# A change to a kernel

A Trainium2 kernel in raw Bass. Each change is traced through the code before it is run; then its result is given, and at the end why.

## The inputs

From the reference program:

~~~python
D_MODEL = 1024
BATCH = 1
SEQ = 1024
DEPTH = 2
DEC_BATCH = 8
DEC_SEQ = 8
PAST_LEN = 8192
PAGE_SIZE = 128
N_EVEN = (DEPTH + 1) // 2
N_ODD = DEPTH // 2
HEAD_DIM = 64
SB_HEADS = 8
SB_WIDTH = SB_HEADS * HEAD_DIM
SB_BLOCK = 128
SSM_WIDTH = D_MODEL // 2
SSM_GROUP = 16
SSM_GROUPS = SSM_WIDTH // SSM_GROUP
SSM_STATE = 64
DIL_PATTERNS = ((128, 1), (512, 4), (2048, 16))
DIL_HEADS = 4
DIL_WIDTH = DIL_HEADS * HEAD_DIM
DIL_BLOCK = 128
ML_HEADS = 4
ML_HEAD_DIM = 128
ML_WIDTH = ML_HEADS * ML_HEAD_DIM
ML_CHUNK = 64
D_FF = 4 * D_MODEL
ROPE_THETA = 10000.0
LN_EPS = 1e-5
DN_ALPHA = (2 * DEPTH) ** 0.25
DN_BETA = (8 * DEPTH) ** -0.25
EVEN_IN = 3 * SB_WIDTH + SSM_WIDTH
EVEN_OUT = SB_WIDTH + SSM_WIDTH
ODD_IN = 3 * len(DIL_PATTERNS) * DIL_WIDTH + 4 * ML_WIDTH + 2 * ML_HEADS
ODD_OUT = DIL_WIDTH + ML_WIDTH
kernel_name = "hybrid_sb_s5_dilated_mlstm_step"
~~~

The reference program's inputs, by name, type and shape:

~~~text
x_prompt: float32 [1, 1024, 1024]
x_sample: float32 [8, 8, 1024]
cache_sb_kv: float32 [1, 640, 128, 2, 8, 64]
state_ssm: float32 [1, 8, 2, 32, 64]
cache_dil0_kv: float32 [1, 8, 128, 2, 4, 64]
cache_dil1_kv: float32 [1, 8, 512, 2, 4, 64]
cache_dil2_kv: float32 [1, 8, 2048, 2, 4, 64]
state_mlstm_c: float32 [1, 8, 4, 128, 128]
state_mlstm_n: float32 [1, 8, 4, 128]
state_mlstm_m: float32 [1, 8, 4]
page_table: int32 [8, 64]
w_in_even: float32 [1, 1024, 2048]
w_out_even: float32 [1, 1024, 1024]
sb_bias: float32 [1, 8]
ssm_lambda_re: float32 [1, 32, 64]
ssm_lambda_im: float32 [1, 32, 64]
ssm_log_dt: float32 [1, 32]
ssm_b_re: float32 [1, 32, 64, 16]
ssm_b_im: float32 [1, 32, 64, 16]
ssm_c_re: float32 [1, 32, 16, 64]
ssm_c_im: float32 [1, 32, 16, 64]
ssm_d: float32 [1, 32, 16]
ssm_w_glu: float32 [1, 512, 512]
w_in_odd: float32 [1, 1024, 4360]
w_out_odd: float32 [1, 768, 1024]
mlstm_b_if: float32 [1, 2, 4]
ln_mix_g: float32 [2, 1024]
ln_mix_b: float32 [2, 1024]
ln_ffn_g: float32 [2, 1024]
ln_ffn_b: float32 [2, 1024]
ffn_w1: float32 [2, 1024, 4096]
ffn_w2: float32 [2, 4096, 1024]
~~~

## The kernel

This version passes the check below. Parts that the changes do not touch are left out, as marked.

~~~python
from contextlib import ExitStack
import numpy as np
import concourse.bass as bass
import concourse.mybir as mybir
F32 = mybir.dt.float32
I32 = mybir.dt.int32
F32R = mybir.dt.float32r
ALU = mybir.AluOpType
ACT = mybir.ActivationFunctionType
AX = mybir.AxisListType
P = 128
SEQ = 1024
DB, DS = 8, 8
NSMP = DB * DS
NT = SEQ + NSMP
D = 1024
KD = D // P
TT = 9
NTP = TT * P
N_SLICES = [(0, 512), (512, 512), (1024, NSMP)]
EPS = 1e-5
ALPHA = 4 ** 0.25
# ... lines 23 to 27 left out
def rows_of(t):
    return P if t < TT - 1 else NSMP
# ... lines 30 to 33 left out
        self.nc, self.io, self.ctx = nc, io, ctx
# ... lines 35 to 47 left out
    def sem(self, name):
        self.sems.append(self.nc.alloc_semaphore(name))
        return self.sems[-1]
    def late_sem(self, name, value):
        sem = self.nc.alloc_semaphore(name)
# ... lines 53 to 64 left out
class Ahead:
    def __init__(self, K, name, shape, source, side="right", at=None):
        self.K, self.source, self.ctx = K, source, ExitStack()
# ... lines 68 to 71 left out
        self.ready = K.nc.alloc_semaphore(name + "_ld")
# ... lines 73 to 83 left out
    def __init__(self, eng, sem, base=0):
        self.eng, self.sem, self.n, self.base = eng, sem, 0, base
# ... lines 86 to 93 left out
def turn_and_project(K, T, xH, xL, qT_at, uT_at):
    nc, io = K.nc, K.io
    w_in = io["w_in_even"][0].rearrange("(k p) n -> p k n", p=P)
    RING, PIECES, NB = 4, 4, 6
    PK = KD // PIECES
    with ExitStack() as ctx:
# ... lines 100 to 108 left out
        banks = [ctx.enter_context(nc.psum_tensor(f"pe_b{i}", [P, 512], F32)) for i in range(NB)]
        turn_b = [ctx.enter_context(nc.psum_tensor(f"pe_t{i}", [P, 4, P], F32)) for i in range(2)]
        x_loaded, w_loaded = [K.sem(f"pe_x{i}") for i in range(RING)], [K.sem(f"pe_w{i}") for i in range(4)]
        ident_loaded, turned, x_high, x_low, padded = (K.sem("pe_" + n) for n in ("id", "trn", "xh", "xl", "pad"))
        w_high, w_low, done, v_stored, const_set = (K.sem("pe_" + n) for n in ("wh", "wl", "done", "vst", "const"))
# ... lines 114 to 131 left out
        def high_weights(a, s):
            a.wait_ge(w_loaded[HOME[s]], 16 * NTH[s])
            for n in range(PIECES):
                source, high, _ = w_parts(s, n)
                a.activation(high, source, ACT.Copy).then_inc(w_high, 1)
        def low_weights(v, s):
            for n in range(PIECES):
                source, high, low = w_parts(s, n)
# ... lines 140 to 146 left out
        def low_tile(v, t):
            r = rows_of(t)
            for h in range(2):
                f, cols = slice(4 * h, 4 * h + 4), slice(t * P, t * P + r)
                v.wait_ge(x_high, 2 * t + h + 1)
                v.tensor_tensor(xL[:, f, cols], turn_b[h][:, :, 0:r], xH[:, f, cols].bitcast(F32), ALU.subtract).then_inc(x_low, 1)
        def copy(eng, which, run, split_tile, split_weights):
# ... lines 154 to 157 left out
            for i, u in enumerate(units):
                s, kind, f, n0, nn = u
# ... lines 160 to 178 left out
        with nc.Block() as block:
# ... lines 180 to 240 left out
            def _(pe):
# ... lines 242 to 251 left out
                for i, u in enumerate(units):
                    s, kind, f, n0, nn = u
                    if kind == "v" and s == 0:
                        pe.wait_ge(x_low, 2 * f + 2)
# ... lines 256 to 268 left out
                    else:
                        for k in range(KD):
                            if i == begin[s] and k % PK == 0:
                                pe.wait_ge(w_low, PIECES * s + k // PK + 1)
# ... lines 273 to 278 left out
def stick_prompt(K, T, I, space):
    nc, io = K.nc, K.io
    NB = SEQ // P
# ... lines 282 to 292 left out
        loaded, cleared, logits, left, read, summed, weights, turned, out_done, out_copied, kept = (
            K.sem("sp_" + n) for n in ("ld", "clr", "lg", "left", "read", "sum", "w", "trn", "od", "oc", "kept"))
# ... lines 295 to 453 left out
        self.K = K
# ... lines 455 to 466 left out
        io = self.K.io
# ... lines 468 to 490 left out
    nc, io = K.nc, K.io
# ... lines 492 to 744 left out
        self.K = K
# ... lines 746 to 751 left out
        io, ld = self.K.io, self.loaded
        flat = lambda n: io[n][0].rearrange("g p -> (g p)").rearrange("(j p) -> p j", p=P)
        with self.K.nc.allow_non_contiguous_dma(reason="small"):
# ... lines 755 to 762 left out
class SpaceFactors:
    def __init__(self, K, I, ctx):
        self.K, self.I = K, I
# ... lines 766 to 788 left out
    def vector(self, v):
# ... lines 790 to 803 left out
        v.sem_inc(self.lrdt_set, 1)
# ... lines 805 to 819 left out
        v.sem_inc(self.red_set, 1)
# ... lines 821 to 883 left out
def state_space(K, T, I, F):
    nc, io = K.nc, K.io
    uT = T["uT"]
    K.sems.append(I.loaded)
    with ExitStack() as ctx:
# ... lines 889 to 909 left out
        banks = [ctx.enter_context(nc.psum_tensor(f"s5_b{i}", [P, 512], F32)) for i in range(8)]
# ... lines 911 to 917 left out
        with nc.Block() as block:
# ... lines 919 to 943 left out
            def _(a):
# ... lines 945 to 961 left out
                a.sem_inc(S["h0"], 1)
# ... lines 963 to 978 left out
            def _(v):
# ... lines 980 to 989 left out
                for r, (x, y, op, sem) in enumerate(((0, 1, ALU.subtract, S["wr"]), (1, 0, ALU.add, S["wi"]))):
# ... lines 991 to 994 left out
                    v.sem_inc(sem, 1)
                def output_weights():
# ... lines 997 to 1007 left out
                    v.sem_inc(S["ca"], 1)
# ... lines 1009 to 1033 left out
                def back(q):
# ... lines 1035 to 1046 left out
                    v.sem_inc(S["Hn"], 1)
# ... lines 1048 to 1054 left out
                def sample_finals():
# ... lines 1056 to 1067 left out
                    v.sem_inc(S["fin"], 1)
# ... lines 1069 to 1074 left out
                v.sem_inc(S["lastr"], 1)
# ... lines 1076 to 1078 left out
                v.tensor_copy(outp[:, :, :], banks[7][0:SJ, 0:2 * P].rearrange("p (r s) -> p r s", r=2)).then_inc(S["osem"], 1)
                for q in range(4):
                    v.wait_ge(S["fturn"], 2 + q)
                    v.tensor_copy(outs[:, 4 * q:4 * q + 4, :], banks[3 if q % 2 else 7][0:2 * DB, :].rearrange("p (j s) -> p j s", j=4)).then_inc(S["osem"], 1)
# ... lines 1083 to 1172 left out
def gate_and_project(K, T, ahead):
    nc, io = K.nc, K.io
    GATES = [(0, 1), (1, 2), (3, 3), (6, 2)]
    NG = len(GATES)
    with ExitStack() as ctx:
        sb = lambda name, shape: ctx.enter_context(nc.sbuf_tensor("gp_" + name, shape, F32))
        wg, sq, y = sb("wg", [P, 4, 512]), sb("sq", [P, 4, NT]), sb("y", [P, 4, NT])
        banks = [ctx.enter_context(nc.psum_tensor(f"gp_b{i}", [P, 512], F32)) for i in range(8)]
# ... lines 1181 to 1185 left out
        with nc.Block() as block:
# ... lines 1187 to 1214 left out
            def _(a):
# ... lines 1216 to 1219 left out
                for i, (s, f) in enumerate(units):
# ... lines 1221 to 1223 left out
                    a.activation(sq[:, f, tokens(s)], banks[i % 8][:, 0:GATES[s][1] * NC], ACT.Sigmoid).then_inc(gates, 1)
            @block.tensor
            def _(pe):
                pe.wait_ge(ld, 16)
                for i, (s, f) in enumerate(units):
# ... lines 1229 to 1232 left out
                    for k in range(4):
                        mm = pe.matmul(banks[i % 8][:, 0:GATES[s][1] * NC], wg[:, k, f * P:(f + 1) * P], y[:, k, tokens(s)],
                                       start=(k == 0), stop=(k == 3))
                    mm.then_inc(done, 1)
def project_and_norm(K, tag, weights, kt, residual, gain, bias, high_part, low, ahead, given=None, high_w=None):
    nc, io = K.nc, K.io
    LAG = 2
    with ExitStack() as ctx:
        sb = lambda name, shape: ctx.enter_context(nc.sbuf_tensor(f"{tag}_{name}", shape, F32))
        w = weights.w
        gb, given_gb = sb("gb", [P, 2, D]), sb("ggb", [P, 2, D]) if given else None
        stats, agg, std, rstd = sb("stats", [P, TT, 2, 6]), sb("agg", [P, TT, 2]), sb("std", [P, TT]), sb("rstd", [P, TT])
        out_b = [ctx.enter_context(nc.psum_tensor(f"{tag}_b{i}", [P, 512], F32)) for i in range(4)]
        turn_b = [ctx.enter_context(nc.psum_tensor(f"{tag}_t{i}", [P, 4, P], F32)) for i in range(4)]
        if high_w:
            low_w = nc.alloc_sbuf_tensor_at(tag + "_wl", [P, kt, D], F32R, offset=high_w.raw_at)
        x_high, x_split, w_high, w_split = (K.sem(f"{tag}_{n}") for n in ("xh", "xs", "wh", "ws"))
        given_loaded = K.sem(f"{tag}_gg")
        x_loaded = [K.sem(f"{tag}_x{t}") for t in range(TT)]
        gb_loaded, done, added, steps, agg_ready, std_ready = (K.sem(f"{tag}_{n}") for n in ("gb", "dn", "ad", "dve", "agg", "std"))
        centred, scaled, normed, turned, high, split = (K.sem(f"{tag}_{n}") for n in ("cen", "scl", "nrm", "trn", "high", "low"))
        with nc.Block() as block:
            @block.sync
            def _(sp):
# ... lines 1257 to 1260 left out
                    for n in range(2):
                        sp.dma_start(given_gb[:, n, :], given[n].partition_broadcast(P)).then_inc(given_loaded, 16)
                sp.dma_start(gb[:, 0, :], gain.partition_broadcast(P)).then_inc(gb_loaded, 16)
                sp.dma_start(gb[:, 1, :], bias.partition_broadcast(P)).then_inc(gb_loaded, 16)
# ... lines 1265 to 1270 stand in the diff
            def _(pe):
                def project(t):
                    r = rows_of(t)
                    for c in range(2):
                        u = 2 * t + c
                        if u >= 4:
                            pe.wait_ge(added, u - 3)
                        ts, cs = slice(t * P, t * P + r), slice(c * 512, (c + 1) * 512)
                        if high_w and c == 0:
                            pe.wait_ge(x_split, t + 1)
                        for k in range(kt):
                            if high_w is None:
                                mm = pe.matmul(out_b[u % 4][0:r, :], K.xT[:, k, ts], w[:, k, cs], start=(k == 0), stop=(k == kt - 1))
                                continue
                            if t == 0:
                                pe.wait_ge(w_split, c * kt + k + 1)
                            parts = (low[:, k, ts], high_w.part(k)[:, cs]), (high_part[:, k, ts], high_w.part(k)[:, cs]), (low[:, k, ts], low_w[:, k, cs])
                            for n, (x, wk) in enumerate(parts):
                                mm = pe.matmul(out_b[u % 4][0:r, :], x, wk, start=(k == 0 and n == 0), stop=(k == kt - 1 and n == 2))
                        mm.then_inc(done, 1)
                def turn(t):
                    r = rows_of(t)
                    pe.wait_ge(normed, t + 1)
                    for h in range(2):
                        u = 2 * t + h
                        if u >= 4:
                            pe.wait_ge(split, u - 3)
                        for c in range(4):
                            f = (4 * h + c) * P
                            mm = pe.transpose(turn_b[u % 4][:, c, 0:r], K.x[0:r, t, f:f + P], K.ident[0:r, 0:r])
# ... lines 1301 to 1311 stand in the diff
                def add(t):
                    r = rows_of(t)
                    v.wait_ge(x_loaded[t], 16)
                    if given:
# ... lines 1316 to 1319 left out
                    for c in range(2):
                        cols = slice(c * 512, (c + 1) * 512)
                        v.wait_ge(done, 2 * t + c + 1)
                        v.scalar_tensor_tensor(K.x[0:r, t, cols], K.x[0:r, t, cols], ALPHA, out_b[(2 * t + c) % 4][0:r, :],
                                               ALU.mult, ALU.add).then_inc(added, 1)
                        v.wait_ge(added, 2 * t + c + 1)
# ... lines 1326 to 1335 left out
                def add_bias(t):
# ... lines 1337 to 1339 left out
                    v.wait_ge(scaled, t + 1)
                    v.tensor_tensor(K.x[0:r, t, :], K.x[0:r, t, :], gb[0:r, 1, :], ALU.add).then_inc(normed, 1)
                def split_low(t):
                    r = rows_of(t)
                    for h in range(2):
                        v.wait_ge(high, 2 * t + h + 1)
                        f, cols = slice(4 * h, 4 * h + 4), slice(t * P, t * P + r)
                        v.tensor_tensor(low[:, f, cols], turn_b[(2 * t + h) % 4][:, :, 0:r], high_part[:, f, cols].bitcast(F32),
                                        ALU.subtract).then_inc(split, 1)
                def low_tile(t):
                    ts = slice(t * P, t * P + rows_of(t))
                    v.wait_ge(x_high, t + 1)
                    v.tensor_tensor(high_part[:, 0:kt, ts], K.xT[:, 0:kt, ts], low[:, 0:kt, ts].bitcast(F32), ALU.subtract).then_inc(x_split, 1)
                def low_weights(c):
                    for k in range(kt):
                        cs = slice(c * 512, (c + 1) * 512)
                        v.wait_ge(w_high, c * kt + k + 1)
                        v.tensor_tensor(low_w[:, k, cs], w[:, k, cs], high_w.part(k)[:, cs].bitcast(F32), ALU.subtract).then_inc(w_split, 1)
# ... lines 1358 to 1375 left out
            def _(g):
                g.wait_ge(gb_loaded, 32)
                for t in range(TT):
                    r = rows_of(t)
                    g.wait_ge(centred, t + 1)
                    g.tensor_tensor(K.x[0:r, t, :], K.x[0:r, t, :], gb[0:r, 0, :], ALU.mult).then_inc(scaled, 1)
            @block.scalar
            def _(a):
                def high_tile(t):
                    ts = slice(t * P, t * P + rows_of(t))
                    a.activation(low[:, 0:kt, ts], K.xT[:, 0:kt, ts], ACT.Copy).then_inc(x_high, 1)
                if high_w:
                    high_tile(0)
                    a.wait_ge(weights.ready, 16)
                    for c in range(2):
                        for k in range(kt):
                            a.activation(high_w.part(k)[:, c * 512:(c + 1) * 512], w[:, k, c * 512:(c + 1) * 512], ACT.Copy).then_inc(w_high, 1)
                    high_tile(1)
                for t in range(TT + LAG):
# ... lines 1395 to 1400 left out
                    if t >= LAG:
                        s = t - LAG
                        r = rows_of(s)
                        for h in range(2):
                            u = 2 * s + h
                            a.wait_ge(turned, u + 1)
                            if h == 0:
                                a.wait_ge(done, 2 * s + 2)
                            a.activation(high_part[:, 4 * h:4 * h + 4, s * P:s * P + r], turn_b[u % 4][:, :, 0:r], ACT.Copy).then_inc(high, 1)
# ... lines 1410 to 1422 stand in the diff
    with ExitStack() as ctx:
        sb = lambda name, shape, dt=F32: ctx.enter_context(nc.sbuf_tensor(f"{tag}_{name}", shape, dt))
        raw, loaded = first_w1.w, first_w1.ready
        turn = ahead is not None
        w1h = [first_w1.high, sb("w1h_1", [P, KD, FC], F32R)]
        w1l1_at = next_left(nc)
        w1l = [first_w1.low, sb("w1l_1", [P, KD, FC], F32R)]
        w2h, w2l = (sb(n, [P, KF, D], F32R) for n in ("w2h", "w2l"))
        last_w2h, last_w2l = (nc.alloc_sbuf_tensor_at(f"{tag}_last_{n}", [P, KF, D], F32R, offset=at)
                              for n, at in (("w2h", first_w1.high_at), ("w2l", first_w1.low_at)))
        h = sb("h", [P, HSLOTS, THIRDS[0][1]])
        stats, agg = sb("stats", [P, TT, 2, 6]), sb("agg", [P, TT, 2])
        std, rstd, shift = (sb(n, [P, TT]) for n in ("std", "rstd", "shift"))
        gcol = sb("gcol", [P, 2, KD])
# ... lines 1437 to 1442 stand in the diff
        gb_loaded, steps_done, agg_ready, std_ready, shift_ready, normed, scaled_up, biased, turned, turn_kept, stored, first_stored = (
# ... lines 1444 to 1450 stand in the diff
            else:
                eng.wait_ge(normed, t + 1)
        def turned_to(t, k):
            return K.xT[:, k, t * P:t * P + rows_of(t)]
        w1_high, w2_high, w1_split, w2_split = (K.sem(f"{tag}_{n}") for n in ("w1h", "w2h", "w1s", "w2s"))
        def steps(body, last):
            def run(eng):
                body(0, 0)
                with eng.Fori(0, NFC // 2 - 1) as i:
                    body(i, 1)
                    body(i, 2)
                body(NFC // 2 - 1, 1)
                if last:
                    last(NFC // 2 - 1, 2)
            return run
        count = lambda i, c, per, extra=0: i * (2 * per) + (c * per + extra)
        first = lambda i, c: isinstance(i, int) and i == 0 and c == 0
        final = lambda i, c: isinstance(i, int) and 2 * i + c == NFC - 1
        with nc.Block() as block:
            @block.sync
            def _(sp):
                def load_w1(i, c):
                    sp.dma_start(raw[:, :].rearrange("p (k n) -> p k n", k=KD), w1d[:, :, bass.ds(i * (2 * FC) + c * FC, FC)]).then_inc(loaded, 16)
                def load_w2(i, c):
                    sp.dma_start(raw[:, :].rearrange("p (f n) -> p f n", f=KF),
                                 w2d[bass.ds(i * 2 + c, 1)].rearrange("a p f n -> p (a f) n")).then_inc(loaded, 16)
                def body(i, c):
# ... lines 1478 to 1488 stand in the diff
                    load_w2(i, c - 1)
                if turn:
                    with nc.allow_non_contiguous_dma(reason="small"):
                        for n, src in enumerate((gain, bias)):
                            sp.dma_start(gcol[:, n, :], src.rearrange("(k p) -> p k", p=P), allow_slow_non_contiguous=True).then_inc(gb_loaded, 16)
                steps(body, last)(sp)
                if not turn:
                    sp.wait_ge(up, NFC * UP)
                    for n, src in enumerate((gain, bias)):
                        sp.dma_start(gb[:, n, :], src.partition_broadcast(P)).then_inc(gb_loaded, 16)
                for t in range(TT):
# ... lines 1500 to 1504 left out
                    if turn and t == 6:
                        sp.wait_ge(first_stored, 16 * 4)
                        sp.wait_ge(turned, 2 * 4)
                        ahead.start(sp)
# ... lines 1509 to 1511 left out
            def _(pe):
                def products(out, pairs):
                    parts = [p for (ah, al), (bh, bl) in pairs for p in ((ah, bh), (ah, bl), (al, bh))]
                    for n, (a, b) in enumerate(parts):
                        mm = pe.matmul(out, a, b, start=(n == 0), stop=(n == len(parts) - 1))
                    return mm
                def go_up(i, c):
# ... lines 1519 to 1530 stand in the diff
                    pe.wait_ge(h_split, count(i, c, UP, UP))
                    for u in range(DOWN):
                        ts, cs = slice(u // 2 * P, (u // 2 + 1) * P), slice(u % 2 * 512, (u % 2 + 1) * 512)
                        pe.wait_ge(added, count(i, c, DOWN, u + 1))
                        bank = dn_b[(c * DOWN + u) % 4]
                        if u < DOWN - 2:
                            mm = products(bank[:, :], [((hh[:, s, k, ts], hl[:, s, k, ts]), (w2h[:, k, cs], w2l[:, k, cs])) for k in range(KF)])
                        else:
                            for n, (k, w) in enumerate((k, w) for k in range(KF) for w in (w2h, w2l)):
                                mm = pe.matmul(bank[:, :], hh[:, s, k, ts], w[:, k, cs], start=(n == 0), stop=(n == 2 * KF - 1))
                        mm.then_inc(down, 1)
                def part_of_sum(u, s):
                    high_w, low_w = ((w2h, w2l), (last_w2h, last_w2l))[s]
                    ts, cs = slice(u // 2 * P, (u // 2 + 1) * P), slice(u % 2 * 512, (u % 2 + 1) * 512)
                    bank = dn_b[u % 4]
                    if u >= DOWN - 2 and s == 0:
                        pe.matmul(bank[0:NSMP, :], K.ident[NSMP:P, NSMP:P], K.x[NSMP:P, TT - 1, cs], start=True, stop=False)
                    for k in range(KF):
                        if u < DOWN - 2:
                            out, high, low = bank[:, :], hh[:, s, k, ts], hl[:, s, k, ts]
                        else:
                            out, high, low = bank[0:NSMP, :], hh[:, s, k, SEQ:NT], hh[:, s, k, NT:NTP]
# ... lines 1553 to 1556 left out
                def go_down_twice():
                    FIRST = 4
                    pe.wait_ge(w2_split, NFC - 1)
                    for u in range(FIRST):
                        pe.wait_ge(added, PAIR * DOWN + u + 1)
                        part_of_sum(u, 0)
                    pe.wait_ge(w2_split, NFC)
                    pe.wait_ge(h_split, NFC * UP)
                    for u in range(DOWN):
                        if u >= FIRST:
                            pe.wait_ge(added, PAIR * DOWN + u + 1)
# ... lines 1568 to 1591 left out
            def _(a):
                def high_w1(i, c, nth):
                    a.wait_ge(loaded, nth)
                    a.activation(flat(w1h[c % 2][:, :, :]), raw[:, :], ACT.Copy).then_inc(w1_high, 1)
                def high_w2(i, c, nth):
                    a.wait_ge(loaded, nth)
                    a.wait_ge(down, count(i, c, DOWN))
                    a.activation(flat(w2h[:, :, :]), raw[:, :], ACT.Copy).then_inc(w2_high, 1)
                def high_last_w2():
                    a.wait_ge(loaded, 32 * NFC)
# ... lines 1602 to 1625 stand in the diff
                steps(body, None)(a)
                def keep_turned(t):
                    r = rows_of(t)
                    for q in range(2 if t < LATE else 1):
                        n = 2 * t + q
                        a.wait_ge(turned, n + 1)
                        for f in range(4):
                            k = 4 * q + f
                            ins = a.activation(turned_to(t, k), up_b[n % 4][:, f * P:f * P + r], ACT.Identity,
# ... lines 1635 to 1645 left out
                            a.activation(K.x[0:r, t, :], K.x[0:r, t, :], ACT.Identity, bias=shift[0:r, t:t + 1],
                                         scale=rstd[0:r, t:t + 1]).then_inc(normed_late if turn else normed, 1)
                    if turn and t >= LAG:
                        keep_turned(t - LAG)
            @block.gpsimd
# ... lines 1651 to 1657 stand in the diff
                        if n0 + nn > SEQ:
                            ins = low(hh[:, c % 2, f, NT:NTP], SEQ, NT, n0)
                        ins.then_inc(h_split, 1)
                steps(body, None)(g)
# ... lines 1662 to 1671 left out
            def _(v):
                def low_last_w2():
                    v.wait_ge(w2_high, NFC)
                    v.tensor_tensor(flat(last_w2l[:, :, :]), raw[:, :], flat(last_w2h[:, :, :]).bitcast(F32), ALU.subtract).then_inc(w2_split, 1)
                def low_w(high_done, low, high, done, i, c):
                    v.wait_ge(high_done, count(i, c, 1, 1))
                    v.tensor_tensor(flat(low[:, :, :]), raw[:, :], flat(high[:, :, :]).bitcast(F32), ALU.subtract).then_inc(done, 1)
                def add(i, c, units):
                    for u in units:
                        t, r, cs = u // 2, rows_of(u // 2) if isinstance(i, int) and 2 * i + c == PAIR else P, slice(u % 2 * 512, (u % 2 + 1) * 512)
                        v.wait_ge(down, count(i, c, DOWN, u + 1))
                        if u == 0:
# ... lines 1684 to 1706 stand in the diff
                    low_w(w1_high, w1l[(c + 1) % 2], w1h[(c + 1) % 2], w1_split, i, c + 1)
                    add(i, c - 1, range(DOWN // 2, DOWN))
                def last(i, c):
                    for t in range(TT + 1):
# ... lines 1711 to 1721 left out
                def statistics(t):
                    r = rows_of(t)
                    for q in range(2):
                        v.wait_ge(added, 4 + PAIR * DOWN + 2 * t + q + 1)
# ... lines 1726 to 1761 left out
def dilated_project(K, G, g, weights, ahead):
    nc, io = K.nc, K.io
# ... lines 1764 to 1767 left out
    with ExitStack() as ctx:
# ... lines 1769 to 1779 left out
        ld, qk_done, v_done, products, rotated, v_copied, turned, copied, v_stored, q_kept = (
# ... lines 1781 to 1783 left out
        x_high, x_split, w_high, w_split, v_high, v_split = (K.sem(tag + n) for n in ("xh", "xs", "wh", "ws", "vh", "vs2"))
        given = lambda t: K.xT[:, :, SEQ:NT] if t == TT - 1 else K.xT[:, :, tile_tokens(g, t)]
        out_p, out_s = io[f"dil{g}_prompt"][0, 0].rearrange("t c h d -> t c (h d)"), io[f"dil{g}_sample"][0].rearrange("b s c h d -> (b s) c (h d)")
        def stores(t):
            if t == TT - 1:
                return [(slice(0, NSMP), out_s[:, :, :])]
            first = SEQ - min(window, SEQ)
# ... lines 1791 to 1798 left out
        with nc.Block() as block:
# ... lines 1800 to 1814 left out
            def _(pe):
                def project(t):
                    r = rows_of(t)
                    pe.wait_ge(x_split, t + 1)
                    if t >= 2:
                        pe.wait_ge(products, t - 1)
                    for k in range(KD):
                        if t == 0:
                            pe.wait_ge(w_split, k + 1)
                        high, low = xh[:, t % 2, k, 0:r], xl[:, t % 2, k, 0:r]
# ... lines 1825 to 1831 left out
                    for k in range(KD):
                        high, low = xh[:, t % 2, k, 0:r], xl[:, t % 2, k, 0:r]
# ... lines 1834 to 1850 left out
            def _(v):
                def low_tile(t):
                    r = rows_of(t)
                    v.wait_ge(x_high, t + 1)
                    v.tensor_tensor(xl[:, t % 2, :, 0:r], given(t), xh[:, t % 2, :, 0:r].bitcast(F32), ALU.subtract).then_inc(x_split, 1)
                low_tile(0)
                for k in range(KD):
                    v.wait_ge(w_high, k + 1)
# ... lines 1859 to 1863 left out
                for t in range(TT):
# ... lines 1865 to 1874 left out
                    ins.then_inc(products, 1)
            @block.gpsimd
            def _(p):
                for t in range(TT):
                    r = rows_of(t)
                    p.wait_ge(products, t + 1)
# ... lines 1881 to 1892 left out
            def _(a):
                def high_tile(t):
# ... lines 1895 to 1897 left out
                    a.activation(xh[:, t % 2, :, 0:r], given(t), ACT.Copy).then_inc(x_high, 1)
                high_tile(0)
                a.wait_ge(weights.ready, 16)
                for k in range(KD):
                    a.activation(wh[:, k, :], w[:, k, :], ACT.Copy).then_inc(w_high, 1)
# ... lines 1903 to 1915 left out
def dilated_both(K, G, g, weights, ahead):
    nc, io = K.nc, K.io
# ... lines 1918 to 1923 left out
    before = [tile_tokens(g - 1, t).start >= tile_step(g - 1) for t in range(NTL)]
    with ExitStack() as ctx:
        sb = lambda name, shape: ctx.enter_context(nc.sbuf_tensor(tag + name, shape, F32))
        ps = lambda name, shape: ctx.enter_context(nc.psum_tensor(f"{tag}ps_{name}", shape, F32))
# ... lines 1928 to 1940 left out
        ld, qk_done, v_done, products, rotated, v_copied, turned, copied, v_stored, q_kept = (
# ... lines 1942 to 1946 left out
        x_high, x_split, w_high, w_split = (K.sem(tag + n) for n in ("xh", "xs", "wh", "ws"))
# ... lines 1948 to 1950 left out
        def stores(t):
            if t == TT - 1:
                return [(slice(0, NSMP), out_s[:, :, :])]
            first = SEQ - min(window, SEQ)
# ... lines 1955 to 1962 left out
        with nc.Block() as block:
# ... lines 1964 to 1980 left out
            def _(pe):
                def project_qk(t):
                    r = rows_of(t)
                    if t >= 2:
                        pe.wait_ge(products, t - 1)
                    pe.wait_ge(x_split, t + 1)
                    for k in range(KD):
                        if t == 0:
                            pe.wait_ge(w_split, k + 1)
                        high, low = xh[t % 2][:, k, 0:r], xl[t % 2][:, k, 0:r]
# ... lines 1991 to 2060 left out
            def _(v):
                step = Chain(v, dv)
                def rope_products(t):
# ... lines 2064 to 2071 left out
                    ins.then_inc(products, 1)
                def centre(u):
# ... lines 2074 to 2083 left out
                    v.sem_inc(m_ready, 1)
# ... lines 2085 to 2096 left out
                def low_tile(t):
                    r = rows_of(t)
                    v.wait_ge(x_high, t + 1)
                    v.tensor_tensor(xl[t % 2][:, :, 0:r], given(t), xh[t % 2][:, :, 0:r].bitcast(F32), ALU.subtract).then_inc(x_split, 1)
                low_tile(0)
                for k in range(KD):
                    v.wait_ge(w_high, k + 1)
# ... lines 2104 to 2116 left out
            def _(p):
                for t in range(TT):
                    r = rows_of(t)
                    p.wait_ge(products, t + 1)
# ... lines 2121 to 2132 left out
            def _(a):
# ... lines 2134 to 2163 left out
                def high_tile(t):
# ... lines 2165 to 2167 left out
                    a.activation(xh[t % 2][:, :, 0:r], given(t), ACT.Copy).then_inc(x_high, 1)
                high_tile(0)
                a.wait_ge(weights.ready, 16)
                for k in range(KD):
                    a.activation(wh[:, k, :], w[:, k, :], ACT.Copy).then_inc(w_high, 1)
# ... lines 2173 to 2190 left out
def last_prompt_and_rows(K, G, weights):
    nc, io = K.nc, K.io
# ... lines 2193 to 2199 left out
    with ExitStack() as ctx:
        sb = lambda name, shape: ctx.enter_context(nc.sbuf_tensor(tag + name, shape, F32))
        ps = lambda name, shape: ctx.enter_context(nc.psum_tensor(f"{tag}ps_{name}", shape, F32))
# ... lines 2203 to 2207 left out
        banks = [ps(f"r{i}", [P, 512]) for i in range(4)]
# ... lines 2209 to 2217 left out
        gs, before, end_m, ends, one, m_out, wo = (row(n, [MH, NSMP]) for n in ("gs", "bf", "em", "ends", "one", "mo", "wo"))
# ... lines 2219 to 2223 left out
        with nc.Block() as block:
# ... lines 2225 to 2305 left out
            def _(v):
                mine, step = Chain(v, own), Chain(v, dv)
                def centre(u):
# ... lines 2309 to 2318 left out
                    v.sem_inc(m_ready, 1)
# ... lines 2320 to 2351 left out
                def ends_of_chunks():
# ... lines 2353 to 2356 left out
                    v.sem_inc(st, 1)
# ... lines 2358 to 2438 left out
def dilated_combine(K, tag, oT, lse, cT, slices):
    nc, io = K.nc, K.io
    ntok = cT.shape[2]
    with ExitStack() as ctx:
# ... lines 2443 to 2445 left out
        banks = [ctx.enter_context(nc.psum_tensor(f"{tag}b{i}", [P, 512], F32)) for i in range(6)]
# ... lines 2447 to 2450 left out
        with nc.Block() as block:
# ... lines 2452 to 2456 left out
            def _(v):
# ... lines 2458 to 2480 left out
                for i, (pair, n0, nn) in enumerate(units):
# ... lines 2482 to 2488 left out
                    v.sem_inc(us, 1)
# ... lines 2490 to 2521 left out
def mlstm_project(K, G, first_slab):
    nc, io = K.nc, K.io
# ... lines 2524 to 2529 left out
    for s, (kind, _, half) in enumerate(SLABS):
# ... lines 2531 to 2539 left out
    early = min(i for i, u in enumerate(units) if u[1] == "kn")
    keys_done = max(i for i, u in enumerate(units) if u[1] == "k") + 1
    NB = 4
# ... lines 2543 to 2551 left out
    with ExitStack() as ctx:
        sb = lambda name, shape: ctx.enter_context(nc.sbuf_tensor("mp_" + name, shape, F32))
        slab = [first_slab.w, sb("w1", [P, KD, MSLAB])]
        w_loaded = [first_slab.ready, K.sem("mp_w1l")]
        banks = [ctx.enter_context(nc.psum_tensor(f"mp_b{i}", [P, 512], F32)) for i in range(NB)]
# ... lines 2557 to 2581 left out
        q_out, mask_ld, mult, red, pv = (K.sem("mp_" + n) for n in ("qo", "mk", "mu", "red", "pv"))
        k_ld, v_ld, q_ld = ([K.sem(f"mp_{n}{i}") for i in range(2)] for n in ("kl", "vl", "ql"))
        raw, centred, exps, scaled, logs, lse_set, turned, l_turned, probs, lse_out, new_out, new_kept, fin, dv = (
            K.sem("mp_" + n) for n in ("raw", "cen", "exp", "scl", "log", "lse", "trn", "ltr", "prb", "lo", "no", "nk", "fin", "dv"))
        cleared, rows_ld, zeroed, masked, gathered = (K.sem("mp_" + n) for n in ("clr", "rld", "zero", "msk", "gat"))
        with nc.Block() as block:
# ... lines 2588 to 2632 left out
            def _(pe):
# ... lines 2634 to 2670 left out
                def turn(g):
                    pe.wait_ge(scaled, g + 1)
# ... lines 2673 to 2687 left out
                def values(g, pair):
                    first, C = DB * g + 2 * pair, per_class[g]
# ... lines 2690 to 2722 left out
            def _(a):
# ... lines 2724 to 2742 left out
                def exponents(g):
# ... lines 2744 to 2747 left out
                    a.wait_ge(scaled, g + 1)
                    a.activation(l[:, :], l[:, :], ACT.Ln).then_inc(logs, 1)
                def keep_probabilities(g):
# ... lines 2751 to 2754 left out
                    C = per_class[g]
# ... lines 2756 to 2798 left out
            def _(v):
# ... lines 2800 to 2819 left out
                def scale(g):
                    v.wait_ge(exps, g + 1)
                    step(v.reciprocal(rl[:, :], l[:, :]))
                    v.tensor_tensor(z[:, :, :], z[:, :, :], wide(rl[:, :], NK), ALU.mult).then_inc(scaled, 1)
# ... lines 2824 to 2857 left out
def mlstm_states(K, G, ahead):
    nc, io = K.nc, K.io
# ... lines 2860 to 2869 left out
    with ExitStack() as ctx:
# ... lines 2871 to 2875 left out
        cs, ns, sns = (nc.alloc_sbuf_tensor_at(name, shape, F32, offset=kept_at + 4 * at) for name, shape, at in (
# ... lines 2877 to 2885 left out
        bank = lambda name, shape: ctx.enter_context(nc.psum_tensor(name, shape, F32))
# ... lines 2887 to 2897 left out
        s_ld, tin, cin, s_sc, ms_, s_ex, s_pr, s_nd, ur, s_hr, s_ht, s_hc, pre, to, co, s_sto, nin, kr, pd = (
            K.sem("ms_" + n) for n in ("ld", "tin", "cin", "sc", "ms", "ex", "pr", "nd", "ur", "hr", "ht", "hc", "pre",
                                       "to", "co", "sto", "nin", "kr", "pd"))
        qz, wsr, nTr, nk, nTd = (K.sem("ms_" + n) for n in ("qz", "wsr", "nTr", "nk", "nTd"))
        cl, st = [K.sem("ms_cl0"), K.sem("ms_cl1")], [K.late_sem(f"ms_st{i}", 32) for i in range(2)]
        with nc.Block() as block:
            @block.sync
            def _(sp):
# ... lines 2906 to 2940 left out
                sp.dma_start(io["mlstm_n_prompt"][0, 0], ns[:, :]).then_inc(sto, 16)
# ... lines 2942 to 3088 left out
            def _(v):
# ... lines 3090 to 3164 left out
                v.sem_inc(nTd, 1)
                v.wait_ge(c_done, 2)
                v.tensor_copy(cs[:, :, :], s_b[:, :, :]).then_inc(fin, 1)
                v.tensor_copy(ns[:, :], h_b[0:MH, :]).then_inc(fin, 1)
# ... lines 3169 to 3226 left out
def program(nc, io):
    with ExitStack() as ctx:
        K = Kernel(nc, io, ctx)
        with ExitStack() as even:
# ... lines 3231 to 3235 left out
            with ExitStack() as attn:
# ... lines 3237 to 3248 left out
                layer = ctx.enter_context(ExitStack())
# ... lines 3250 to 3261 left out
            high, low = K.high_xT("xH0"), ffn.enter_context(nc.sbuf_tensor("xL0", [P, KD, NT], F32R))
            w1 = first_w1(K, 0)
            with nc.sbuf_tensor("po0_wh1", [P, 4, D], F32R) as second:
# ... lines 3265 to 3295 left out
            G["split"] = {1: {"wh": outs + 2 * tile, "wl": w1_at, "xh": (rest, sums + tile), "xl": (kept_at, sums + 2 * tile)},
                          2: {"wh": w1_at, "wl": w2_at, "xh": (outs + 4 * tile, sums + 2 * tile), "xl": (outs + 5 * tile, kept_at)}}
# ... lines 3298 to 3330 left out
        high, low = K.high_xT("xH1"), layer.enter_context(nc.sbuf_tensor("xL1", [P, KD, NT], F32R))
        w1 = first_w1(K, 1)
        with ExitStack() as split:
            high_w = HighWeights(po1_at, *(split.enter_context(nc.sbuf_tensor(f"po1_wh{i}", [P, 3, D], F32R)) for i in range(2)))
            project_and_norm(K, "po1", weights, 6, x_spill, io["ln_mix_g"][1], io["ln_mix_b"][1], high[:, :, :], low[:, :, :], w1,
# ... lines 3336 to 3339 left out
        feed_forward(K, "f1", 1, high[:, :, :], low[:, :, :], w1, io["ln_ffn_g"][1], io["ln_ffn_b"][1], outs)
        w1.close()
class FirstChunk(Ahead):
    def __init__(self, K, layer):
        super().__init__(K, f"w1_{layer}", [P, KD * FC], K.io["ffn_w1"][layer].rearrange("(k p) n -> p k n", p=P)[:, :, 0:FC], side="left")
        self.high_at = next_left(K.nc)
# ... lines 3346 to 3352 stand in the diff
    def set_low(self, v):
        v.wait_ge(self.high_set, 1)
        v.tensor_tensor(self.low[:, :, :].rearrange("p k n -> p (k n)"), self.w[:, :],
                        self.high[:, :, :].rearrange("p k n -> p (k n)").bitcast(F32), ALU.subtract).then_inc(self.low_set, 1)
def first_w1(K, layer):
    return FirstChunk(K, layer)
def group_weights(K, g, at=None):
# ... lines 3360 to 3362 left out
_INS = ["x_prompt", "x_sample", "cache_sb_kv", "state_ssm", "cache_dil0_kv", "cache_dil1_kv", "cache_dil2_kv",
# ... lines 3364 to 3366 left out
        "ffn_w1", "ffn_w2"]
# ... lines 3368 to 3390 left out
    for g, (_, dil) in enumerate(WINDOWS):
# ... lines 3392 to 3402 left out
    for _, dil in WINDOWS:
# ... lines 3404 to 3426 left out
    arrays, io = {}, {}
# ... lines 3428 to 3430 left out
        io[name] = nc.dram_tensor(f"in_{name}", a.shape, _mybir.dt.from_np(a.dtype), kind="ExternalInput").ap()
    for name, a in constants().items():
        arrays[name] = a
        io[name] = nc.dram_tensor(name, a.shape, _mybir.dt.from_np(a.dtype), kind="ExternalInput").ap()
    for name, shape in _OUTS:
        io[name] = nc.dram_tensor(f"out_{name}", shape, _mybir.dt.float32, kind="ExternalOutput").ap()
# ... lines 3437 to 3439 left out
~~~

## The check

Each version is built for the chip and then run in the instruction-level simulator with its race detector on. The run must end, and the outputs must be finite and agree with the reference within bounds. A version can fail by a data race, a semaphore race, a deadlock, NaN or inf, wrong values, a read of memory that it has not written, or a refusal by the build. The simulator fills memory that was never written with NaN and refuses most reads of bytes that still belong to an earlier tile.

## Change 1, to the kernel above

~~~diff
--- before.py
+++ after.py
@@ -1265,6 +1265,7 @@
                 for t in range(1, TT):
                     load(t)
                 ahead.start(sp)
+                ahead.second(sp)
                 for sem, value in K.late:
                     sp.wait_ge(sem, value)
             @block.tensor
@@ -1301,11 +1302,23 @@
                         mm.then_inc(turned, 1)
                 if high_w is None:
                     pe.wait_ge(weights.ready, 16)
+                def early(u):
+                    n0, nn = THIRDS[u // KF]
+                    pe.wait_ge(split, 2 * -(-(n0 + nn) // P))
+                    pe.wait_ge(added, 2 * TT - 3 + u)
+                    unit_of_up(pe, out_b[(u + 2) % 4], u, ahead.high, ahead.low, high_part, low).then_inc(ahead.early, 1)
                 for t in range(TT + LAG):
                     if t < TT:
                         project(t)
                     if t >= LAG:
                         turn(t - LAG)
+                    if t == TT - 1:
+                        pe.wait_ge(ahead.low_set, 1)
+                        early(0)
+                        early(1)
+                    if t == TT:
+                        early(2)
+                early(3)
             @block.vector
             def _(v):
                 step = Chain(v, steps)
@@ -1410,13 +1423,21 @@
                     if t == 5:
                         ahead.set_high(a)
 FC = 256
+KF = FC // P
+EARLY_UNITS = 4
 NFC = 4 * D // FC
 THIRDS = [(0, 364), (364, 364), (728, 360)]
+def unit_of_up(pe, bank, u, w_high, w_low, xH, xL):
+    (n0, nn), fs = THIRDS[u // KF], slice(u % KF * P, (u % KF + 1) * P)
+    for k in range(KD):
+        x_high, x_low = xH[:, k, n0:n0 + nn], xL[:, k, n0:n0 + nn]
+        for n, (w, x) in enumerate(((w_high, x_high), (w_high, x_low), (w_low, x_high))):
+            mm = pe.matmul(bank[:, 0:nn], w[:, k, fs], x, start=(k == 0 and n == 0), stop=(k == KD - 1 and n == 2))
+    return mm
 def feed_forward(K, tag, layer, xH, xL, first_w1, gain, bias, rows, ahead=None):
     nc, io = K.nc, K.io
     w1d = io["ffn_w1"][layer].rearrange("(k p) n -> p k n", p=P)
     w2d = io["ffn_w2"][layer].rearrange("(c f p) n -> c p f n", f=FC // P, p=P)
-    KF = FC // P
     UP, DOWN = KF * 3, 2 * TT
     flat = lambda ap: ap.rearrange("p a b -> p (a b)")
     HSLOTS = 3
@@ -1437,6 +1458,7 @@
         gb = nc.alloc_sbuf_tensor_at(tag + "_gb", [P, 2, D], F32, offset=w1l1_at)
         hh, hl = sb("hh", [P, 2, KF, NTP], F32R), sb("hl", [P, 2, KF, SEQ], F32R)
         up_b = [ctx.enter_context(nc.psum_tensor(f"{tag}_u{i}", [P, 512], F32)) for i in range(4)]
+        up_b = up_b[2:] + up_b[:2]
         dn_b = [ctx.enter_context(nc.psum_tensor(f"{tag}_d{i}", [P, 512], F32)) for i in range(4)]
         up, relu, squared, h_high, h_split, down, added, scaled = (
             K.sem(f"{tag}_{n}") for n in ("up", "relu", "sq", "hh", "hl", "dn", "add", "scl"))
@@ -1444,7 +1466,7 @@
             K.sem(f"{tag}_{n}") for n in ("gb", "dve", "agg", "std", "shf", "nrm", "gn", "bi", "trn", "tk", "sto", "sto0"))
         normed_late, late_kept = K.sem(f"{tag}_nl"), K.sem(f"{tag}_tl")
         LAG, LATE = 2, TT - 2
-        EARLY, PAIR = 2, NFC - 2
+        AFTER, PAIR = 3, NFC - 2
         def wait_normed(eng, t):
             if turn and t >= LATE:
                 eng.wait_ge(normed_late, t - LATE + 1)
@@ -1478,11 +1500,8 @@
                     if not first(i, c):
                         sp.wait_ge(w1_split, count(i, c, 1, 1))
                         load_w2(i, c - 1)
-                    if not final(i, c):
-                        if first(i, c):
-                            sp.wait_ge(w1_split, 1)
-                        else:
-                            sp.wait_ge(w2_split, count(i, c, 1))
+                    if not first(i, c) and not final(i, c):
+                        sp.wait_ge(w2_split, count(i, c, 1))
                         load_w1(i, c + 1)
                 def last(i, c):
                     sp.wait_ge(w2_split, count(i, c, 1, -1))
@@ -1519,12 +1538,11 @@
                     s = c % 2
                     pe.wait_ge(w1_split, count(i, c, 1, 1))
                     for u in range(UP):
-                        f, (n0, nn) = u // 3, THIRDS[u % 3]
-                        if not (first(i, c) and u < 4):
-                            pe.wait_ge(relu, count(i, c, UP, u - 3))
-                        fs, ns = slice(f * P, (f + 1) * P), slice(n0, n0 + nn)
-                        products(up_b[(c * UP + u) % 4][:, 0:nn],
-                                 [((w1h[s][:, k, fs], w1l[s][:, k, fs]), (xH[:, k, ns], xL[:, k, ns])) for k in range(KD)]).then_inc(up, 1)
+                        if first(i, c) and u < EARLY_UNITS:
+                            pe.sem_inc(up, 1)
+                            continue
+                        pe.wait_ge(relu, count(i, c, UP, u - 3))
+                        unit_of_up(pe, up_b[(c * UP + u) % 4], u, w1h[s], w1l[s], xH, xL).then_inc(up, 1)
                 def go_down(i, c):
                     s = c % 2
                     pe.wait_ge(w2_split, count(i, c, 1, 1))
@@ -1602,24 +1620,26 @@
                     a.activation(flat(last_w2h[:, :, :]), raw[:, :], ACT.Copy).then_inc(w2_high, 1)
                 a.sem_inc(w1_high, 1)
                 def body(i, c):
-                    if not first(i, c):
+                    if first(i, c):
+                        high_w1(i, c + 1, count(i, c, 32, 32))
+                    else:
                         high_w2(i, c - 1, count(i, c, 32, 16))
                     for u in range(UP + 1):
                         if u < UP:
-                            nn = THIRDS[u % 3][1]
+                            nn = THIRDS[u // KF][1]
+                            if first(i, c) and u < EARLY_UNITS:
+                                a.wait_ge(first_w1.early, u + 1)
                             a.wait_ge(up, count(i, c, UP, u + 1))
                             if not (first(i, c) and u < HSLOTS):
                                 a.wait_ge(h_split, count(i, c, UP, u + 1 - HSLOTS))
                             a.activation(h[:, u % HSLOTS, 0:nn], up_b[(c * UP + u) % 4][:, 0:nn], ACT.Relu).then_inc(relu, 1)
                         if u >= 1:
-                            f, (n0, nn) = (u - 1) // 3, THIRDS[(u - 1) % 3]
+                            f, (n0, nn) = (u - 1) % KF, THIRDS[(u - 1) // KF]
                             a.wait_ge(squared, count(i, c, UP, u))
                             if u == 1 and not first(i, c):
                                 a.wait_ge(down, count(i, c - 1, DOWN))
                             a.activation(hh[:, c % 2, f, n0:n0 + nn], h[:, (u - 1) % HSLOTS, 0:nn], ACT.Copy).then_inc(h_high, 1)
-                        if u == EARLY and first(i, c):
-                            high_w1(i, c + 1, count(i, c, 32, 32))
-                        if u == EARLY + 1 and final(i, c):
+                        if u == AFTER and final(i, c):
                             high_last_w2()
                     if not first(i, c) and not final(i, c):
                         high_w1(i, c + 1, count(i, c, 32, 32))
@@ -1651,7 +1671,7 @@
             def _(g):
                 def body(i, c):
                     for u in range(UP):
-                        f, (n0, nn) = u // 3, THIRDS[u % 3]
+                        f, (n0, nn) = u % KF, THIRDS[u // KF]
                         g.wait_ge(h_high, count(i, c, UP, u + 1))
                         low = lambda dst, n0, n1, at: g.tensor_tensor(dst, h[:, u % HSLOTS, n0 - at:n1 - at], hh[:, c % 2, f, n0:n1].bitcast(F32), ALU.subtract)
                         ins = low(hl[:, c % 2, f, n0:min(n0 + nn, SEQ)], n0, min(n0 + nn, SEQ), n0)
@@ -1684,23 +1704,26 @@
                             v.wait_ge(added, count(i, c, DOWN, 4))
                         v.tensor_tensor(K.x[0:r, t, cs], K.x[0:r, t, cs], dn_b[(c * DOWN + u) % 4][0:r, :], ALU.add).then_inc(added, 1)
                 v.sem_inc(w1_split, 1)
-                v.memset(K.x[NSMP:P, TT - 1, :], 0.0).then_inc(scaled, 1)
-                for t in range(TT):
-                    r = rows_of(t)
-                    v.tensor_scalar(K.x[0:r, t, :], K.x[0:r, t, :], ALPHA, None, ALU.mult).then_inc(scaled, 1)
-                v.wait_ge(scaled, TT + 1)
-                v.sem_inc(added, 4)
+                def scale_rows():
+                    v.memset(K.x[NSMP:P, TT - 1, :], 0.0).then_inc(scaled, 1)
+                    for t in range(TT):
+                        r = rows_of(t)
+                        v.tensor_scalar(K.x[0:r, t, :], K.x[0:r, t, :], ALPHA, None, ALU.mult).then_inc(scaled, 1)
+                    v.wait_ge(scaled, TT + 1)
+                    v.sem_inc(added, 4)
                 def body(i, c):
-                    if not first(i, c):
+                    if first(i, c):
+                        low_w(w1_high, w1l[(c + 1) % 2], w1h[(c + 1) % 2], w1_split, i, c + 1)
+                    else:
                         low_w(w2_high, w2l, w2h, w2_split, i, c - 1)
                     for u in range(UP):
-                        x = h[:, u % HSLOTS, 0:THIRDS[u % 3][1]]
+                        x = h[:, u % HSLOTS, 0:THIRDS[u // KF][1]]
                         v.wait_ge(relu, count(i, c, UP, u + 1))
                         v.tensor_tensor(x, x, x, ALU.mult).then_inc(squared, 1)
-                        if u == EARLY and first(i, c):
-                            low_w(w1_high, w1l[(c + 1) % 2], w1h[(c + 1) % 2], w1_split, i, c + 1)
-                        if u == EARLY + 1 and final(i, c):
+                        if u == AFTER and final(i, c):
                             low_last_w2()
+                    if first(i, c):
+                        scale_rows()
                     if first(i, c) or final(i, c):
                         return
                     add(i, c - 1, range(DOWN // 2))
@@ -3346,7 +3369,11 @@
         self.high = self.ctx.enter_context(K.nc.sbuf_tensor(f"w1h_{layer}", [P, KD, FC], F32R, side="left"))
         self.low_at = next_left(K.nc)
         self.low = self.ctx.enter_context(K.nc.sbuf_tensor(f"w1l_{layer}", [P, KD, FC], F32R, side="left"))
-        self.high_set, self.low_set = K.sem(f"w1h_{layer}"), K.sem(f"w1l_{layer}")
+        self.high_set, self.low_set, self.early = K.sem(f"w1h_{layer}"), K.sem(f"w1l_{layer}"), K.sem(f"w1e_{layer}")
+        self.next_source = K.io["ffn_w1"][layer].rearrange("(k p) n -> p k n", p=P)[:, :, FC:2 * FC]
+    def second(self, sp):
+        sp.wait_ge(self.low_set, 1)
+        sp.dma_start(self.w[:, :].rearrange("p (k n) -> p k n", k=KD), self.next_source).then_inc(self.ready, 16)
     def set_high(self, a):
         a.wait_ge(self.ready, 16)
         a.activation(self.high[:, :, :].rearrange("p k n -> p (k n)"), self.w[:, :], ACT.Copy).then_inc(self.high_set, 1)
~~~

### Trace

1. Hunks, in order.
- a. SP in `project_and_norm`: `ahead.second(sp)` after `ahead.start(sp)`.
- b. PE: `early(u)`, u = 0..3, writes `out_b[(u+2)%4]`, reads `ahead.high/low`, `high_part`, `low`; waits `split`, `added`, `low_set`; increments `ahead.early`.
- c. `KF` global, `EARLY_UNITS = 4`, `unit_of_up` with third `u // KF`, feature `u % KF`.
- d. `up_b` rotated by two.
- e. `EARLY` becomes `AFTER = 3`.
- f. SP in `feed_forward`: first-trip `load_w1` and its `w1_split` wait removed.
- g. `go_up`: four first units replaced by `pe.sem_inc(up, 1)`.
- h. ACT: `high_w1` of chunk 1 moved to the front; waits on `first_w1.early`; new unit order.
- i. GpSimd: new unit order.
- j. DVE: `low_w` of chunk 1 first; `scale_rows` moved after the first chunk's squares.
- k. `FirstChunk`: semaphore `early`, `next_source`, `second`.

2. Unit order (c, g, h, i, j). KF = 2, UP = 6. Units 0..5 are (third, f) = (0,0), (0,1), (1,0), (1,1), (2,0), (2,1). PE, ACT, GpSimd and DVE all use `THIRDS[u // KF]` and `u % KF`. GpSimd's `n0 + nn > SEQ` branch now fires at u = 4, 5 (728 + 360 = 1088), once per f, as two units did before. The product order (wh·xh, wh·xl, wl·xh) matches `products`. Consistent on all four engines.

3. `early` waits on `split`. `split_low` increments twice per tile, total 18. u = 0, 1: tokens to 364, three tiles, `split >= 6`. u = 2, 3: tokens to 728, six tiles, `split >= 12`. At t = 8 PE has issued `turn(6)`, so tiles 0..5 are turned. `split_low(t)` waits `high >= 2t+h+1`, so `split` also covers ACT's write of `high_part`. Both x halves are ordered before the early reads.

4. `early` waits on `added`, total 18. early(0): bank 2, last projection unit u = 14, freed at `added >= 15 = 18-3+0`. early(1): bank 3, unit 15, 16. early(2): bank 0, unit 16, 17. early(3): bank 1, unit 17, 18. Every count matches the bank's last user. The DVE instructions after `added` (statistics) are left out; the passing `project` waits on the same counter for the same reuse and the printed `add` reads the bank only in the instruction that increments it.

5. Deadlock at `pe.wait_ge(ahead.low_set, 1)` at t = 8? ACT's `set_high` runs at `t == 5`, needing `ready >= 16` from `ahead.start`. The DVE position of `set_low` lies in left-out lines 1358 to 1375. PE at t = 8 has issued all projections and turns 0..6, so only a `set_low` placed behind `split_low(7)` would block; that is not shown. early(0) needs `add(7)`, whose `done` counts are already issued; early(2) needs `add(8)` after `project(8)`. No printed cycle.

6. `second` (a, k). SP waits `low_set >= 1`, then overwrites `w`. `set_low` waits `high_set`, so both readers of chunk 0 in `w` have completed. `ready` goes 16 to 32. Is `a.wait_ge(self.ready, 16)` ambiguous? The second DMA is issued only after `low_set`, which follows that wait through `high_set`; it cannot be met by the second load. The `K.late` waits follow unchanged.

7. `loaded` counts in `feed_forward` (f, h). First trip: `high_w1(0, 1, 32)` waits `loaded >= 32`, the second DMA in full. Body (0,1): SP waits `w1_split >= count(0,1,1,1) = 2` (DVE's `sem_inc` plus `low_w` of chunk 1), loads w2 chunk 0 to 48; `high_w2` waits `count(0,1,32,16) = 48`; then `w2_split >= 1`, `load_w1` chunk 2 to 64 = `count(0,1,32,32)`. Final: 16 + 16 loads give 512 = `32 * NFC`. The removed `w1_split >= 1` guard is replaced by `low_set`. `low_w(w1_high, ..., 0, 1)` waits `w1_high >= 2`: `sem_inc` plus the moved copy. It writes `w1h[1]`, `w1l[1]`, first writes in this block. Counts hold.

8. `pe.sem_inc(up, 1)` four times (g). `up` goes 1..4 by sequencer increments, then 5, 6 by matmul completion of u = 4, 5. No earlier matmul of this block increments `up`, so order is fixed. ACT additionally waits `first_w1.early >= u+1`, incremented on the last matmul; the Trainium skill, TensorE page, states matmuls complete in program order. u = 4 waits `relu >= 1`, writes rotated `up_b[0]`, which relu 0 read. u = 5: `relu >= 2`. Body (0,1), u = 0: bank 6 % 4 = 2, `relu >= 3`. Ring reuse is guarded. `early` is created in `FirstChunk.__init__` by `K.sem`; when `K.sems` are cleared or freed is in left-out lines. `ready` uses `alloc_semaphore` directly, so it outlives a stage; `high_set` and `low_set` are used only within `project_and_norm`, while `early` is used across two blocks. If it is reset at the end of `project_and_norm`, ACT's wait in `feed_forward` never passes; if freed, it may alias a new semaphore. This is not decidable from printed lines.

9. `scale_rows` moved (j). `added` gets its 4 after the squares of chunk 0. `go_down(0,0)` waits `added >= 1`; it runs later and the squares depend only on relu. `add` for chunk 0 runs in body (0,1), after `v.wait_ge(scaled, TT+1)`. K.x is scaled before any add. `AFTER = 3` equals `EARLY + 1`; any other use of `EARLY` is not printed.

10. The handoff through PSUM (b, d, h). early(u) writes tensor `po_b{(u+2)%4}`, allocated in `project_and_norm`'s `ExitStack`, freed on return. `feed_forward` allocates `{tag}_u0..3` first; with the same allocation order they take banks 0..3, and the rotation gives `up_b[u]` = `_u[(u+2)%4]`, the same physical bank. On silicon PSUM data persist, and the addresses would line up. ACT's first relu reads `up_b[0][:, 0:364]`, tensor `f0_u2`. Who writes those bytes under that name before the read? PE skips units 0..3, and u = 4, the first write to `f0_u2`, waits on that very relu. The bytes were last written as `po0_b2`. The check states that the simulator refuses most reads of bytes that still belong to an earlier tile. This read is such a case, on every schedule.

11. Ranking. Step 10 is certain once `feed_forward` starts: the relu for u = 0 reads PSUM bytes owned by the freed `out_b` tensor. Step 8's semaphore lifetime could come first, as a hang at `first_w1.early`, but it rests on unseen lines. Steps 2 to 7 and 9 close. The forecast is a refused read of another tile's data at the first relu of layer 0's feed-forward.

Verdict before the run: it reads memory that it has not written, or goes out of bounds (chance of passing: 22 in 100).

### Result

The version read memory that it had not written, or went out of bounds.

~~~text
RuntimeError: Attempt to read data for psum tensor f0_u2 (id: 51) accessed memory that's potentially conflicting with
  - po0_b2 (line 1245, 
~~~

## Trying a fix

Step 10 found this: the message's `f0_u2` is the rotated `up_b[0]`, and `po0_b2`, to which "line 1245" belongs before the message is cut, is `out_b[2]`. The four handed-over tensors must stay allocated and be read under their own handles; `early`, also crossing stages, needs that lifetime.

~~~diff
--- before.py
+++ after.py
@@ -1243,5 +1243,6 @@
         gb, given_gb = sb("gb", [P, 2, D]), sb("ggb", [P, 2, D]) if given else None
         stats, agg, std, rstd = sb("stats", [P, TT, 2, 6]), sb("agg", [P, TT, 2]), sb("std", [P, TT]), sb("rstd", [P, TT])
-        out_b = [ctx.enter_context(nc.psum_tensor(f"{tag}_b{i}", [P, 512], F32)) for i in range(4)]
+        ahead.bank_ctx = ExitStack()
+        out_b = ahead.banks = [ahead.bank_ctx.enter_context(nc.psum_tensor(f"{tag}_b{i}", [P, 512], F32)) for i in range(4)]
         turn_b = [ctx.enter_context(nc.psum_tensor(f"{tag}_t{i}", [P, 4, P], F32)) for i in range(4)]
         if high_w:
@@ -1458,6 +1459,7 @@
         gb = nc.alloc_sbuf_tensor_at(tag + "_gb", [P, 2, D], F32, offset=w1l1_at)
         hh, hl = sb("hh", [P, 2, KF, NTP], F32R), sb("hl", [P, 2, KF, SEQ], F32R)
-        up_b = [ctx.enter_context(nc.psum_tensor(f"{tag}_u{i}", [P, 512], F32)) for i in range(4)]
-        up_b = up_b[2:] + up_b[:2]
+        ctx.enter_context(first_w1.bank_ctx)
+        up_b = first_w1.banks[2:] + first_w1.banks[:2]
+        K.sems.append(first_w1.early)
         dn_b = [ctx.enter_context(nc.psum_tensor(f"{tag}_d{i}", [P, 512], F32)) for i in range(4)]
         up, relu, squared, h_high, h_split, down, added, scaled = (
@@ -3370,5 +3372,6 @@
         self.low_at = next_left(K.nc)
         self.low = self.ctx.enter_context(K.nc.sbuf_tensor(f"w1l_{layer}", [P, KD, FC], F32R, side="left"))
-        self.high_set, self.low_set, self.early = K.sem(f"w1h_{layer}"), K.sem(f"w1l_{layer}"), K.sem(f"w1e_{layer}")
+        self.high_set, self.low_set = K.sem(f"w1h_{layer}"), K.sem(f"w1l_{layer}")
+        self.early = K.nc.alloc_semaphore(f"w1e_{layer}")
         self.next_source = K.io["ffn_w1"][layer].rearrange("(k p) n -> p k n", p=P)[:, :, FC:2 * FC]
     def second(self, sp):
~~~

ACT now reads the tensors that `early(u)` wrote, after `first_w1.early`. PSUM still holds eight banks: four `out_b` with four `turn_b`, then the same four with `dn_b`. The stack of contexts closes them when `feed_forward` ends. `early` is listed in `K.sems` only there, as `state_space` lists `I.loaded`. The remaining risk lies in left-out stage endings and in a later fault of the new order or counts that the refused read hid. Chance of passing: 80 in 100.

The patched version passed the check.

The patch removes exactly what the check refused: one set of live tensors now serves `early(u)` and the first relus, and the change's early units, order and overlap all stay. The banks were likely the same before, so in this hand-over the patch likely only quiets the check for a program that does the same; it also stops the sharing from resting on the order of allocation. The run passed, though not on a chip. "`early`, also crossing stages, needs that lifetime" is a guess at left-out lines: the refused read already stood behind the wait on `first_w1.early`. That hunk's need is unproven.

## Why change 1 failed

The deciding rule is the check's: most reads of bytes that still belong to an earlier tile are refused, whatever the bytes hold. The kernel before the change never met it, because in `go_up` PE wrote every `up_b` bank under its own name before ACT read it.

Likely only the checker objects: ACT waits on `first_w1.early`, the two tensors overlap, and the Trainium skill, "PSUM — Partial Sum Buffer", states that nothing resets PSUM data within a process. The failing version was not run on a chip.

The trace in hindsight. The forecast was right, and step 10 decided it. One sentence of step 7 is false as written: `low_w` writes only `w1l[1]`, and `w1h[1]` is written by ACT's `high_w1`; its counts hold. Step 2 says too much of DVE, which uses `THIRDS[u // KF]` but not `u % KF`; the square needs no feature index. Step 11 counts steps 5 and 9 as closed, though both had left a point open. Step 10 took it that the new tensors get the banks of `out_b`; the message confirms the overlap for one pair. Step 5 rested on left-out lines for the place of `set_low`, step 8 on the lifetime of `early`, step 9 on other uses of `EARLY`. The patched version keeps the wait on `low_set` and `second` unchanged and passed, so the deadlock of step 5 does not occur in the simulator. The failing run got past the first wait on `first_w1.early`, so the hang feared in step 8 did not come there. As the patched version allocates `early` differently, its pass does not settle what the `K.sem` line alone would do later.

To carry over. When work is moved early so that one block leaves results in PSUM or SBUF for the next, check that the reader names the same tensor object the writer wrote and that its allocation spans both blocks; most reads of a fresh tensor landing on the same bytes are refused before it has been written under its own name.
